# A change to a kernel

A Trainium2 kernel in raw Bass. Each change is traced through the code before it is run; then its result is given, and at the end why.

## The inputs

From the reference program:

~~~python
D_MODEL = 1024
BATCH = 1
SEQ = 512
DEPTH = 1
GRID_W = 64
CTX_LEN = 256
HEAD_DIM = 64
ATT_W = D_MODEL // 2
NA_HEADS = ATT_W // HEAD_DIM
NA_ROWS_MAX = 8
NA_COLS = 16
NA_QCOLS = 16
SG_W = D_MODEL // 4
SG_GROUPS = 4
SG_CHUNK = 128
CV_W = D_MODEL // 4
CV_GROUPS = 4
CV_KERNEL = 31
MIX_W = ATT_W + SG_W + CV_W
N_IN = 3 * ATT_W + 2 * SG_W + 2 * CV_W
D_FF = 256 * ((8 * D_MODEL // 3 + 255) // 256)
FFN_KERNEL = 3
EPS = 1e-6
NEG_INF = -1e30
ATT_HEADS = 8
ATT_WIDTH = ATT_HEADS * HEAD_DIM
CONV_GROUPS = 8
CONV_WIDTH = D_MODEL - ATT_WIDTH
CONV_K = 3
FFN_CONV_K = 3
D_FF_2 = 2816
Q_BLOCK = 128
RMS_EPS = 1e-6
IN_COLS = 3 * ATT_WIDTH + 3 * CONV_WIDTH + 2 * D_MODEL
IN_SPLITS = (ATT_WIDTH, 2 * ATT_WIDTH, 3 * ATT_WIDTH,
             3 * ATT_WIDTH + CONV_WIDTH, 3 * ATT_WIDTH + 2 * CONV_WIDTH,
             3 * ATT_WIDTH + 3 * CONV_WIDTH, 3 * ATT_WIDTH + 3 * CONV_WIDTH + D_MODEL)
_drawn_inputs = setup_inputs
def setup_inputs(seed=0):
    out = dict(first_inputs(seed))
    for name, value in second_inputs(seed + 1).items():
        if name != "x":
            out[name + "_2"] = value
    return out
def setup_inputs(seed=0):
    import zlib
    import numpy as np
    out = dict(_drawn_inputs(seed))
    spreads = {}
    factors = {'norm1_g': 2.992,
     'na_rpb': 4.91,
     'sg_norm_g': 6.116,
     'sg_norm_b': 8.0,
     'sg_b': 3.152,
     'cv_b': 8.0,
     'cv_norm_g': 18.297,
     'cv_norm_b': 40.027,
     'ffn_conv_b': 21.477,
     'norm2_g': 6.006}
    for name, (base, spread) in spreads.items():
        noise = np.random.default_rng([zlib.crc32(name.encode()), seed]).standard_normal(out[name].shape)
        drawn = base * np.exp(spread * noise) if base else spread * noise
        out[name] = __import__('jax').numpy.asarray(drawn.astype(out[name].dtype))
    for name, factor in factors.items():
        out[name] = (out[name] * factor).astype(out[name].dtype)
    return out
~~~

## The kernel

This version passes the check below. Parts that the changes do not touch are left out, as marked.

~~~python
from contextlib import ExitStack
import numpy as np
import concourse.bass as bass
from concourse import mybir
from concourse.alu_op_type import AluOpType as ALU
F32 = mybir.dt.float32
F32R = mybir.dt.float32r
ACT = mybir.ActivationFunctionType
AX = mybir.AxisListType
P = 128
D = 1024
KC = D // P
T = 512
TT = T // P
CTX = 256
CT = CTX // P
HD = 64
HEADS = 8
ATT = HEADS * HD
AC = ATT // P
SG = 256
SC = SG // P
CV = 256
CC = CV // P
TAPS = 31
PAD = TAPS // 2
DFF = 2816
FC = DFF // P
GRID_W = 64
ROWS = T // GRID_W
WIN = 16
SPAN = 32
GROUP = 8
CBLK = GRID_W // WIN
RPB_W = 31
WINDOW = WIN + (ROWS - 1) * RPB_W + SPAN
SPAN_START = [min(max(WIN * b - WIN // 2, 0), GRID_W - SPAN) for b in range(CBLK)]
SPAN_OFFS = sorted({SPAN_START[b] - WIN * b for b in range(CBLK)}, reverse=True)
SCALE = HD ** -0.5
EPS = 1e-6
NEG = -1e30
SLOT = 1024
COLUMN_SIZES = [
# ... lines 44 to 49 left out
COLUMNS = {}
# ... lines 51 to 54 left out
N_COLUMNS = _at
CONST_SIZES = [
# ... lines 57 to 59 left out
CONSTS = {}
# ... lines 61 to 64 left out
N_CONSTS = _at
class Queue:
    def __init__(self, engine, sem):
        self.engine, self.sem, self.count, self.waited = engine, sem, 0, {}
    def wait(self, *after):
        need = {}
        for sem, count in flat(after):
            if count > self.waited.get(sem.num, 0):
                self.waited[sem.num] = count
                need[sem.num] = (sem, count)
        for sem, count in need.values():
            self.engine.wait_ge(sem, count)
    def do(self, step, *after):
        self.wait(*after)
        self.count += 1
        step(self.engine).then_inc(self.sem, 1)
        return (self.sem, self.count)
    def load(self, counter, dst, src, *after):
        self.wait(*after)
        counter[1] += 16
        self.engine.dma_start(dst, src).then_inc(counter[0], 16)
        return (counter[0], counter[1])
def flat(marks):
    out = []
    for m in marks:
        if m is None:
            continue
        out += flat(m) if isinstance(m, list) else [m]
    return out
class Banks:
    def __init__(self, tensors, turning):
        self.tensors, self.free, self.turning, self.at = tensors, [None] * len(tensors), turning, -1
    def take(self):
        self.at = (self.at + 1) % self.turning
        return self.at
class WeightStream:
    RAW, SPLIT = 3, 3
    def __init__(self, order, pauses, raw, hi, lo, counters, sync, act, dve):
        self.pauses = list(pauses)
        self.order, self.raw, self.hi, self.lo, self.counters = order, raw, hi, lo, counters
        self.sync, self.act, self.dve, self.takers = sync, act, dve, {}
        self.raw_free, self.split_free = [None] * self.RAW, [None] * self.SPLIT
        self.arrived, self.ready = {}, {}
        self.loaded = self.prepared = self.n_split = self.next = self.used = 0
        for _ in range(self.RAW):
            self.load_next()
    def load_next(self):
        i = self.loaded
        if i < len(self.order):
            _, src, n, _ = self.order[i]
            slot = i % self.RAW
            dst = self.raw[:, slot, 0:n]
            if len(src.shape) == 3:
                dst = dst.rearrange("p (k n) -> p k n", k=src.shape[1])
            self.arrived[i] = self.sync.load(self.counters[slot], dst, src, self.raw_free[slot])
            self.loaded += 1
    def prepare_next(self):
# ... lines 122 to 137 left out
        self.load_next()
    def prepare_ahead(self):
        while (self.prepared < len(self.order) and self.n_split < self.used + self.SPLIT
               and self.prepared not in self.pauses[:1]):
            self.prepare_next()
    def resume(self):
        if self.prepared in self.pauses[:1]:
            self.pauses.pop(0)
            self.prepare_ahead()
    def next_tile(self, ahead=True):
        if ahead:
            self.prepare_ahead()
        while self.order[self.next][0] != "split":
            self.next += 1
        self.next += 1
        self.used += 1
        return self.ready[self.next - 1]
def two_blocks(nc, io, out):
    with ExitStack() as whole:
        def sb(stack, name, shape, dt=F32):
            return stack.enter_context(nc.sbuf_tensor(name, shape, dt))
        def counter(name):
            return [whole.enter_context(nc.semaphore(name)), 0]
        pe, act, dve, pool, sync = (
            Queue(engine, counter(f"s_{name}")[0])
            for name, engine in (("pe", nc.tensor), ("act", nc.scalar), ("dve", nc.vector), ("pool", nc.gpsimd),
                                 ("sync", nc.sync)))
        def everyone():
            return [(q.sem, q.count) for q in (pe, act, dve, pool)]
        x = sb(whole, "x_res", [P, KC, T])
        h_hi = sb(whole, "h_hi", [P, KC, T], F32R)
        h_lo = sb(whole, "h_lo", [P, KC, T], F32R)
        cols = sb(whole, "cols_sb", [P, N_COLUMNS])
        consts = sb(whole, "consts_sb", [P, N_CONSTS])
# ... lines 172 to 174 left out
        squares = sb(whole, "squares", [P, 2, T])
# ... lines 176 to 183 left out
        bank = [whole.enter_context(nc.psum_tensor(f"bank{b}", [P, T], F32)) for b in range(8)]
        banks = Banks(bank, 6)
        free = banks.free
        NORM_BANKS = (6, 7)
        def col(name, i=0):
            at = COLUMNS[name][0] + i
            return cols[:, at:at + 1]
        def cols_of(name):
            at, n = COLUMNS[name]
            return cols[:, at:at + n]
        def const(name):
            at, n = CONSTS[name]
            return consts[:, at:at + n]
        identity = const("identity")
        SIDE_BY_SIDE = 2
        def blocks_of(name):
            w = io[name]
            n_out, _, kc, _ = w.shape
            sizes = [kc] if kc <= KC else [8, 7, 7]
            return [[("split", w[o, :, sum(sizes[:i]):sum(sizes[:i + 1]), :], n * P, (sum(sizes[:i]), n))
                     for i, n in enumerate(sizes)] for o in range(n_out)]
        def wide_of(name):
            w = io[name]
            return [[("split", w[t, :, :, :], w.shape[2] * w.shape[3], (t * w.shape[2], w.shape[2]))]
                    for t in range(w.shape[0])]
        def in_turn(plans, extra=(), each=0):
            extra, order = list(extra), []
            for tile in (t for tiles in plans for t in tiles):
                order.append(tile)
                order += extra[:each]
                del extra[:each]
            return order + extra
# ... lines 216 to 223 left out
        for half in (range(AC, KC), range(AC)):
            order += [("split", io["w_out"][o, :, half[0]:half[-1] + 1, :], AC * P, (half[0], AC)) for o in range(KC)]
        pauses = [len(order) + 1]
        up = blocks_of("w_ffn_up")
        order += in_turn([up[i] for f in range(FC) for i in (f, FC + f)])
        order += in_turn(blocks_of("w_ffn_down"))
        pauses.append(len(order) + 1)
        order += in_turn(blocks_of("w_qk2") + wide_of("w_v2"))
        order += in_turn(blocks_of("w_conv3"))
        gates, atts, convs = blocks_of("w_gates2"), blocks_of("w_att2"), blocks_of("w_convb2")
        order += in_turn([p for o in range(KC) for p in (gates[o], gates[KC + o], atts[o], convs[o])])
        order += in_turn(blocks_of("w_out2"))
        pauses.append(len(order) + 1)
        up = blocks_of("w_up2")
        order += in_turn([up[i] for f in range(FC) for i in (f, FC + f)])
        order += in_turn(blocks_of("w_down2"))
        silu_c = sb(whole, "silu_c", [P, KC, 2])
        c_in = sync.load(counter("s_c"), silu_c[:, :, :], io["c_cols"])
        x_in = [act.load(counter(f"s_x{i}"), x[:, 2 * i:2 * i + 2, :], io["x"][:, 2 * i:2 * i + 2, :])
                for i in range(KC // 2)]
        cols_in = act.load(counter("s_cols"), cols[:, :], io["cols"])
        consts_in = act.load(counter("s_consts"), consts[:, :], io["consts"])
        stream = WeightStream(order, pauses, raw, w_hi, w_lo, [counter(f"s_raw{i}") for i in range(WeightStream.RAW)],
                              sync, act, dve)
        ones_set = dve.do(lambda e: e.memset(ones[:, :], 1.0))
        def product(e, dst, lhs_hi, lhs_lo, rhs_hi, rhs_lo, first, last):
            e.matmul(dst, lhs_hi, rhs_lo, start=first, stop=False)
            e.matmul(dst, lhs_lo, rhs_hi, start=False, stop=False)
            return e.matmul(dst, lhs_hi, rhs_hi, start=False, stop=last)
        def linear_steps(b, n_tiles, chunks, src_hi, src_lo, src_marks):
            first, last = min(chunks), max(chunks)
            for _ in range(n_tiles):
                s, w_marks, (k0, n) = stream.next_tile()
                for j in range(n):
                    k, w = k0 + j, slice(j * P, (j + 1) * P)
                    mark = pe.do(lambda e: product(e, bank[b][:, :], w_hi[:, s, w], w_lo[:, s, w], src_hi[:, k, :],
                                                   src_lo[:, k, :], k == first, k == last),
                                 w_marks, src_marks[k], free[b] if k == first else None)
                    if j == n - 1:
                        stream.split_free[s] = [mark]
                    yield
            return b, mark
        def finished(steps):
            while True:
                try:
                    next(steps)
                except StopIteration as end:
                    return end.value
        def linear(n_tiles, k_total, src_hi, src_lo, src_marks):
            return finished(linear_steps(banks.take(), n_tiles, range(k_total), src_hi, src_lo, src_marks))
        def linear_side_by_side(k_total, src_hi, src_lo, src_marks):
# ... lines 275 to 277 left out
            for k in range(k_total):
                w = slice(k * P, (k + 1) * P)
                for i, (s, w_marks, _) in enumerate(tiles):
                    b = out_banks[i]
                    marks[i] = pe.do(lambda e: product(e, bank[b][:, :], w_hi[:, s, w], w_lo[:, s, w], src_hi[:, k, :],
                                                       src_lo[:, k, :], k == 0, k == k_total - 1),
                                     w_marks, src_marks[k], free[b] if k == 0 else None)
            for i, (s, _, _) in enumerate(tiles):
                stream.split_free[s] = [marks[i]]
            return list(zip(out_banks, marks))
        def linears(n, k_total, src_hi, src_lo, src_marks):
            yield from linear_side_by_side(k_total, src_hi, src_lo, src_marks)
            for _ in range(n - SIDE_BY_SIDE):
                yield linear(1, k_total, src_hi, src_lo, src_marks)
        def split(value, mark, dst_hi, dst_lo, dst_free=None):
            hi = act.do(lambda e: e.activation(dst_hi, value, ACT.Copy), mark, dst_free)
            lo = dve.do(lambda e: e.tensor_tensor(dst_lo, value, dst_hi.bitcast(F32), ALU.subtract), mark, hi, dst_free)
            return [hi, lo]
        square_free, buffer_free = [None, None], [None, None]
        turn = {"norm": 0, "square": 0, "buffer": 0}
        class Norm:
            def __init__(self, n_tok, total=None):
                self.n_tok, self.total, self.total_mark = n_tok, total, everyone()
                self.waiting, self.seen, self.summed = None, 0, 0
                self.b = NORM_BANKS[turn["norm"] % 2]
                self.at = (turn["norm"] % 2) * TT
                turn["norm"] += 1
            def square(self, v, mark, scale=1.0):
                self.add_waiting()
                first, self.seen = self.seen == 0, self.seen + 1
                if self.total is not None and first:
                    self.total_mark = act.do(lambda e: e.activation(self.total, v, ACT.Square, scale=scale), mark,
                                             self.total_mark)
                    return
                i = turn["square"] % len(square_free)
                turn["square"] += 1
                m = act.do(lambda e: e.activation(squares[:, i, 0:self.n_tok], v, ACT.Square, scale=scale), mark,
                           square_free[i])
                self.waiting = (i, m)
            def add_waiting(self):
                if self.waiting is not None:
                    (i, m), self.waiting = self.waiting, None
                    part = squares[:, i, 0:self.n_tok]
                    if self.total is None:
                        self.sum_over_partitions(part, m, KC)
                        square_free[i] = [self.mark]
                    else:
                        self.total_mark = dve.do(lambda e: e.tensor_tensor(self.total, self.total, part, ALU.add), m,
                                                 self.total_mark)
                        square_free[i] = [self.total_mark]
            def sum_over_partitions(self, part, mark, parts):
                k, nt = self.summed, self.n_tok // P
                self.summed += 1
                def sums(e):
                    for t in range(nt):
                        mm = e.matmul(bank[self.b][:, t:t + 1], part[:, t * P:(t + 1) * P], ones[:, :],
                                      start=(k == 0 and t == 0), stop=(k == parts - 1 and t == nt - 1),
                                      skip_group_check=True)
                    return mm
                self.mark = pe.do(sums, mark, ones_set, free[self.b] if k == 0 else None)
            def end_of_sums(self):
                if self.total is not None and not self.summed:
                    self.sum_over_partitions(self.total, self.total_mark, 2)
                    (i, m), self.waiting = self.waiting, None
                    self.sum_over_partitions(squares[:, i, 0:self.n_tok], m, 2)
                    square_free[i] = [self.mark]
                self.add_waiting()
                stream.resume()
            def factors(self):
                self.end_of_sums()
                nt, b, at = self.n_tok // P, self.b, self.at
                s, f = std[:, at:at + nt], rstd[:, at:at + nt]
                root = act.do(lambda e: e.activation(s, bank[b][:, 0:nt], ACT.Sqrt, scale=1.0 / D, bias=col("eps")),
                              self.mark, cols_in)
                return f, [dve.do(lambda e: e.reciprocal(f, s), root), root]
            def finish(self):
                f, marks = self.factors()
                return self.b, spread(f, marks, self.b)
        def spread(f, marks, b):
            def mm(e):
                for t in range(f.shape[1]):
                    m = e.matmul(bank[b][:, t * P:(t + 1) * P], f[:, t:t + 1].to_broadcast([P, P]), identity,
                                 start=True, stop=True)
                return m
            return pe.do(mm, marks, consts_in)
        def apply_norm(factor_bank, factor_mark, chunk, chunk_marks, n_tok, a_of, b_of, params, dst_hi, dst_lo, dst_free):
            marks, factor = [], bank[factor_bank][:, 0:n_tok]
            lows, last = [], None
            for k in range(KC):
                i = turn["buffer"] % 2
                turn["buffer"] += 1
                src, v, n, a = chunk(k), exact[:, i, 0:n_tok], normed[:, i, 0:n_tok], a_of(k)
                if b_of is None:
                    last = dve.do(lambda e: e.scalar_tensor_tensor(out=v, in0=src, scalar=a, in1=factor, op0=ALU.mult,
                                                                   op1=ALU.mult),
                                  factor_mark, chunk_marks[k], params, buffer_free[i])
                    value, hi = last, act.do(lambda e: e.activation(dst_hi(k), v, ACT.Copy), last, dst_free)
                else:
                    last = dve.do(lambda e: e.tensor_tensor(n, src, factor, ALU.mult),
                                  factor_mark, chunk_marks[k], buffer_free[i])
                    value, hi = modulate(n, last, a, b_of(k), params, i, dst_hi(k), dst_free)
                lows.append((k, i, v, value, hi))
                while len(lows) > (1 if k < KC - 1 else 0):
                    marks.append(low_part(dst_hi, dst_lo, dst_free, *lows.pop(0)))
            free[factor_bank] = [last]
            return marks
        def modulate(n, mark, a, b, params, i, hi_k, dst_free):
            v = exact[:, i, 0:n.shape[-1]]
            value = pool.do(lambda e: e.tensor_scalar(v, n, a, b, ALU.mult, ALU.add), mark, params, buffer_free[i])
            return value, act.do(lambda e: e.activation(hi_k, as_read(n, hi_k), ACT.Identity, scale=a, bias=b),
                                 mark, params, dst_free)
        def low_part(dst_hi, dst_lo, dst_free, k, i, v, value, hi):
            lo = dve.do(lambda e: e.tensor_tensor(dst_lo(k), as_read(v, dst_lo(k)), dst_hi(k).bitcast(F32), ALU.subtract),
                        value, hi, dst_free)
            buffer_free[i] = [value, hi, lo]
            return [hi, lo]
        def as_read(a, like):
            return a if len(like.shape) == 2 else a.rearrange("p (r g c) -> p r g c", g=like.shape[2], c=like.shape[3])
        def flat_chunks(h):
            return lambda k: h[:, k, :]
        def causal_or_centred(src, y, w_col, w0, shifts, mark, y_free, bias=None):
            centre = shifts.index(0)
            w = col(w_col, w0 + centre)
# ... lines 401 to 414 left out
        mod_ctx = sb(ada, "mod_ctx", [P, 2 * KC])
        gain_ctx = sb(ada, "gain_ctx", [P, KC])
        mixer = ExitStack()
        k_loc = sb(mixer, "k_loc", [P, AC, T])
        q_loc = sb(mixer, "q_loc", [P, AC, T])
        k_ctx = sb(mixer, "k_ctx", [P, AC, CTX])
# ... lines 421 to 434 left out
        cv_scratch = sb(mixer, "cv_scratch", [P, CC, T])
# ... lines 436 to 438 left out
        xc = sb(context, "xc", [P, KC, CTX])
        hc_hi = sb(context, "hc_hi", [P, KC, CTX], F32R)
        hc_lo = sb(context, "hc_lo", [P, KC, CTX], F32R)
        silu_c_m = act.do(lambda e: e.activation(silu_c[:, :, :], silu_c[:, :, :], ACT.Silu), c_in)
        ada_marks, junk_free = {}, [None]
        def ada_turned(tile, what, mark):
            half, k = what
            def mm(e):
                for n in range(D // T):
                    m = e.matmul(bank[2 * half + n][0:2, :], silu_c[:, k, :], tile[:, n * T:(n + 1) * T],
                                 start=(k == 0), stop=(k == KC - 1))
                return m
            ada_marks[what] = pe.do(mm, mark, silu_c_m)
            return ada_marks[what]
        def turned_back(half, rows):
            copies = []
            for n, q in ((0, act), (1, dve)):
                src, dst = bank[2 * half + n][0:2, :], rows[0:2, n, :]
                step = (lambda e: e.activation(dst, src, ACT.Copy)) if q is act else (lambda e: e.tensor_copy(dst, src))
                copies.append(q.do(step, ada_marks[half, KC - 1]))
                free[2 * half + n] = [copies[n]]
            def mm(e):
                for j in range(KC):
                    m = e.transpose(bank[4][:, 2 * (half * KC + j):2 * (half * KC + j) + 2],
                                    rows[0:2, j // 4, j % 4 * P:(j % 4 + 1) * P], identity[0:2, 0:2])
                return m
            return pe.do(mm, copies, consts_in)
        cv_mark, cv_taps = [None] * CC, [0] * CC
        pads = [dve.do(lambda e: e.memset(cv_in[:, :, s], 0.0)) for s in (slice(0, PAD), slice(PAD + T, T + 2 * PAD))]
        def conv_taps(n):
            for c, q in ((0, dve), (1, pool)):
                for i in range(cv_taps[c], min(cv_taps[c] + n, TAPS) if cv_mark[c] else 0):
                    src, w, acc = cv_in[:, c, i:i + T], col("cv_w", c * TAPS + i), cv_acc[:, c, :]
                    if i and q is pool:
                        part = squares[:, i % 2, :]
                        m = pool.do(lambda e: e.tensor_scalar(part, src, w, 0.0, ALU.mult, ALU.add), cv_mark[c], square_free[i % 2])
                        cv_mark[c] = pool.do(lambda e: e.tensor_tensor(acc, acc, part, ALU.add), m)
                        square_free[i % 2] = [cv_mark[c]]
                        continue
                    if i == 0:
                        step = lambda e: e.tensor_scalar(acc, src, w, col("cv_b", c), ALU.mult, ALU.add)
                    else:
                        step = lambda e: e.scalar_tensor_tensor(out=acc, in0=src, scalar=w, in1=acc, op0=ALU.mult, op1=ALU.add)
                    cv_mark[c] = q.do(step, cv_mark[c], pads, cols_in)
                if cv_mark[c]:
                    cv_taps[c] = min(cv_taps[c] + n, TAPS)
        def ada_rows(tile, j, mark):
            ada_marks[j] = dve.do(lambda e: e.tensor_tensor_reduce(
                out=ada_products[:, :], in0=tile, in1=silu_row[:, :], scale=1.0, scalar=0.0, op0=ALU.mult, op1=ALU.add,
                accum_out=mod_raw[:, j:j + 1]), mark, silu_row_m, junk_free[0])
            junk_free[0] = ada_marks[j]
            conv_taps(1)
            return ada_marks[j]
        stream.takers = {"ada_turned": ada_turned, "ada_rows": ada_rows}
        norm1 = Norm(T, exact[:, 0, :])
        for k in range(KC):
            norm1.square(x[:, k, :], x_in[k // 2])
            stream.prepare_next()
        for _ in range(2):
            stream.prepare_next()
# ... lines 499 to 515 left out
        xc_in = pool.load(counter("s_xc"), xc[:, :, :], io["ctx"])
# ... lines 517 to 526 left out
        gain_x = dve.do(lambda e: e.scalar_tensor_tensor(out=gain_ctx[:, :], in0=mod_ctx[:, KC:2 * KC], scalar=1.0,
                                                         in1=cols_of("norm1_g"), op0=ALU.add, op1=ALU.mult), mod_x)
        for _ in range(SIDE_BY_SIDE):
            stream.prepare_next()
        def grid_of(a):
            return a.rearrange("p (g r c) -> p r g c", r=ROWS, c=GROUP)
        def rows_of(a):
            return a.rearrange("p (r g c) -> p r g c", r=ROWS, c=GROUP)
        h_marks, lows = [], []
        dst_hi, dst_lo = lambda k: grid_of(h_hi[:, k, :]), lambda k: grid_of(h_lo[:, k, :])
        for k in range(KC):
            value, hi = modulate(x_normed[k], x_normed_marks[k], gain[:, k:k + 1], mod[:, k:k + 1], gain_m, k % 2,
                                 dst_hi(k), None)
            h_marks.append(low_part(dst_hi, dst_lo, None, k, k % 2, exact[:, k % 2, :], value, hi))
        silu_row_m = act.do(lambda e: e.activation(silu_row[:, :], silu_row[:, :], ACT.Silu), row_in)
        cv_products = linears(2 * CC, KC, h_hi, h_lo, h_marks)
        for c in range(CC):
            (ba, ma), (bg, mg) = next(cv_products), next(cv_products)
            dst = cv_in[:, c, PAD:PAD + T]
            sig = act.do(lambda e: e.activation(rows_of(dst), grid_of(bank[bg][:, :]), ACT.Sigmoid), mg)
            cv_mark[c] = dve.do(lambda e: e.tensor_tensor(rows_of(dst), grid_of(bank[ba][:, :]), rows_of(dst), ALU.mult),
                                ma, sig)
            free[bg], free[ba] = [sig], [cv_mark[c]]
            if c == 0:
                norm_ctx = Norm(CTX, cv_scratch[:, 0, 0:CTX])
                for k in range(KC):
                    norm_ctx.square(xc[:, k, :], xc_in)
        stream.prepare_ahead()
        r, m = norm_ctx.finish()
        hc_marks = apply_norm(r, m, lambda k: xc[:, k, :], [xc_in] * KC, CTX, lambda k: gain_ctx[:, k:k + 1],
                              lambda k: mod_ctx[:, k:k + 1], gain_x, flat_chunks(hc_hi), flat_chunks(hc_lo), None)
        sg_vT, sg_vT_marks = cv_scratch, []
        for c in range(SC):
            b, m = linear(1, KC, h_hi, h_lo, h_marks)
            sg_vT_marks.append(act.do(lambda e: e.activation(rows_of(sg_vT[:, c, :]), grid_of(bank[b][:, :]),
                                                             ACT.Gelu_apprx_tanh), m))
            free[b] = [sg_vT_marks[c]]
            conv_taps(1)
        sg_u = []
        for c in range(SC):
            b, m = linear(1, KC, h_hi, h_lo, h_marks)
            sg_u.append(act.do(lambda e: e.activation(rows_of(sg_out[:, c, :]), grid_of(bank[b][:, :]),
                                                      ACT.Gelu_apprx_tanh), m))
            free[b] = [sg_u[c]]
            conv_taps(1)
        sg_v_ready, before = [], None
        for t in range(TT):
            v, b = sg_v[:, t, :], banks.take()
            def turn_over(e):
                for c in range(SC):
                    m = e.transpose(bank[b][:, c * P:(c + 1) * P], sg_vT[:, c, t * P:(t + 1) * P], identity)
                return m
            m = pe.do(turn_over, sg_vT_marks, consts_in, free[b])
            m = act.do(lambda e: e.activation(v, bank[b][:, 0:SG], ACT.Copy, accum_out=stats[:, 0:1]), m, before)
            free[b] = [m]
            m = dve.do(lambda e: e.tensor_scalar(stats[:, 1:2], stats[:, 0:1], 1.0 / SG, None, ALU.mult), m)
            m = dve.do(lambda e: e.tensor_scalar(v, v, stats[:, 1:2], None, ALU.subtract), m)
            m = act.do(lambda e: e.activation(sg_square[:, :], v, ACT.Square, accum_out=stats[:, 2:3]), m)
            m = act.do(lambda e: e.activation(stats[:, 3:4], stats[:, 2:3], ACT.Sqrt, scale=1.0 / SG, bias=col("eps")), m)
            m = dve.do(lambda e: e.reciprocal(stats[:, 4:5], stats[:, 3:4]), m)
            m = dve.do(lambda e: e.scalar_tensor_tensor(out=v, in0=v, scalar=stats[:, 4:5], in1=sg_norm_g, op0=ALU.mult,
# ... lines 588 to 590 left out
        q_marks, k_marks, kc_marks = [None] * AC, [None] * AC, [None] * AC
# ... lines 592 to 594 left out
            def mm(e):
                for rhs_hi, rhs_lo, dst in ((h_hi, h_lo, bank[b][:, :]), (hc_hi, hc_lo, bank[bc][:, 0:CTX])):
                    for k in range(KC):
                        w = slice(k * P, (k + 1) * P)
                        m = product(e, dst, w_hi[:, s, w], w_lo[:, s, w], rhs_hi[:, k, :], rhs_lo[:, k, :], k == 0, k == KC - 1)
                return m
# ... lines 601 to 612 left out
                def mm(e):
                    for j in range(n):
                        k, w = k0 + j, slice(j * ATT, (j + 1) * ATT)
                        m = product(e, bank[vb[t]][:, :], own_hi[:, k, tok], own_lo[:, k, tok], w_hi[:, s, w],
                                    w_lo[:, s, w], k == 0, k == KC - 1)
                    return m
# ... lines 619 to 632 left out
        biased = sb(attention, "biased", [P, len(SPAN_OFFS), HEADS, SPAN // GROUP, ROWS, GROUP])
        rel_in = sync.load(counter("s_rel"), rel[:, :, :], io["rel_rows"], handed)
        sg_done = []
        for c in range(SC):
            b = banks.take()
            def mix(e):
                for t in range(TT):
                    for g in (2 * c, 2 * c + 1):
                        p0 = (g % 2) * 64
                        m = e.matmul(bank[b][p0:p0 + 64, t * P:(t + 1) * P], sg_v[:, t, g * 64:(g + 1) * 64],
                                     sg_wT[:, g, :], start=True, stop=True)
                return m
            m = pe.do(mix, sg_v_ready, sg_in, free[b])
            mixed = bank[b][:, :].rearrange("p (t q) -> p t q", t=TT)
            bias = sg_b[:, c, :].unsqueeze(1).to_broadcast([P, TT, P])
            m = dve.do(lambda e: e.tensor_tensor(mixed, mixed, bias, ALU.add), m)
            m = dve.do(lambda e: e.tensor_tensor(sg_out[:, c, :], bank[b][:, :], sg_out[:, c, :], ALU.mult), m, sg_u[c])
            free[b] = [m]
            sg_done.append(m)
        def take_queries(c, b, m):
            q_marks[c] = act.do(lambda e: e.activation(q_loc[:, c, :], bank[b][:, :], ACT.Copy, scale=SCALE), m)
            free[b] = [q_marks[c]]
        b, m = linear(1, KC, h_hi, h_lo, h_marks)
        take_queries(0, b, m)
        conv_taps(TAPS)
        bias_in = {}
        for h in range(HEADS):
            for v, off in enumerate(SPAN_OFFS):
# ... lines 661 to 663 left out
                rows = bass.AP(rows.tensor, rows.offset, [rows.ap[0], [RPB_W, ROWS], [GROUP, SPAN // GROUP], [1, GROUP]])
                bias_in[v, h] = pool.do(lambda e: e.tensor_tensor(
                    biased[:, v, h, :, :, :].rearrange("p g r c -> p r g c"), rows, hidden, ALU.add),
                    rel_in, consts_in, handed)
        mix_marks = [None] * KC
        probs, probs_t = normed, exact
# ... lines 670 to 675 left out
        def add_gated(o, b, m, gate_at):
            g = mod[:, gate_at + o:gate_at + o + 1]
            x_marks[o] = dve.do(lambda e: e.scalar_tensor_tensor(
                out=x[:, o, :], in0=bank[b][:, :], scalar=g, in1=x[:, o, :], op0=ALU.mult, op1=ALU.add),
                m, mod_rest, x_marks[o])
            free[b] = [x_marks[o]]
        x_marks = [None] * KC
# ... lines 683 to 734 left out
        def scores(i):
# ... lines 736 to 739 left out
            S = bank[u]
            local = S[:, 0:ROWS * SPAN]
            def mm(e):
                e.matmul(local, q, kl, start=True, stop=True)
                return e.matmul(S[:, ROWS * SPAN:T], q, k_ctx[part, c, :], start=True, stop=True)
# ... lines 745 to 754 left out
        def turn_over(i):
            u = i % 2
            B = bank[2 + u]
            def mm(e):
                for n in range(T // P):
                    m = e.transpose(B[:, n * P:(n + 1) * P], probs[:, u, n * P:(n + 1) * P], identity)
                return m
            m = pe.do(mm, normalised[i], free[2 + u])
            probs_free[u] = [m]
            copied[i] = act.do(lambda e: e.activation(probs_t[:, u, :], B[:, :], ACT.Copy), m, probs_t_free[u])
            free[2 + u] = [copied[i]]
# ... lines 766 to 771 left out
            def mm(e):
                for n, v in enumerate(values):
                    m = e.matmul(bank[ob][p0:p0 + HD, b * P:(b + 1) * P], v[:, h * HD:(h + 1) * HD],
                                 probs_t[:, u, n * P:(n + 1) * P], start=(n == 0), stop=(n == len(values) - 1))
                return m
# ... lines 777 to 861 left out
        NZ = sum(T - P * j for j in range(TT))
# ... lines 863 to 881 left out
                def mm(e):
                    for j in range(n):
                        k, w, tok = k0 + j, slice(j * ATT, (j + 1) * ATT), slice(t * P, (t + 1) * P)
                        m = product(e, bank[vb[t]][:, :], h_hi[:, k, tok], h_lo[:, k, tok], w_hi[:, s, w], w_lo[:, s, w],
                                    k == 0, k == KC - 1)
                    return m
# ... lines 888 to 893 left out
        VALUES_BANK, BETWEEN_BANK = NORM_BANKS
# ... lines 895 to 898 left out
                def own_product():
                    return finished(linear_steps(BETWEEN_BANK, 1, range(KC), h_hi, h_lo, h_marks))
# ... lines 901 to 915 left out
        DIAG = [slice(j * P, (j + 1) * P) for j in range(TT)]
        OFF_AT = [T, T + 3 * P, T + 5 * P]
        def off(j, q_from, q_to=TT):
            return slice(OFF_AT[j] + (q_from - j - 1) * P, OFF_AT[j] + (q_to - j - 1) * P)
        PARTS = [(0, slice(0, T), 0), (1, slice(T, T + 3 * P), 0), (1, slice(T + 5 * P, NZ), 3 * P), (2, slice(T + 3 * P, T + 5 * P), 0)]
        def where(columns):
            for n, part, at in PARTS:
                if part.start <= columns.start and columns.stop <= part.stop:
                    return n, slice(columns.start - part.start + at, columns.stop - part.start + at)
# ... lines 925 to 929 left out
            def mm(e):
                for j in range(TT):
                    keys = k2[part, c, j * P:(j + 1) * P]
                    m = e.matmul(bank[0][:, DIAG[j]], keys, q2[part, c, j * P:(j + 1) * P], start=True, stop=True)
                    if j < TT - 1:
                        n, at = where(off(j, j + 1))
                        m = e.matmul(bank[n][:, at], keys, q2[part, c, (j + 1) * P:T], start=True, stop=True)
                return m
# ... lines 938 to 950 left out
        def stick_logarithm(h):
            ss = sp[:, h % 2, :]
            ln_ready[h] = act.do(lambda e: e.activation(ss, ss, ACT.Ln, bias=col("one")), exp_ready[h])
        def stick_softplus(h):
            zz, ss, v = z[:, h % 3, :], sp[:, h % 2, :], h % 2
            m = dve.do(lambda e: e.scalar_tensor_tensor(out=ss, in0=zz, scalar=0.0, in1=ss, op0=ALU.max, op1=ALU.add), ln_ready[h])
            hi = dve.do(lambda e: e.tensor_copy(sp_hi[:, v, :], ss), m, split_sp_free[v])
            lo = dve.do(lambda e: e.tensor_tensor(sp_lo[:, v, :], ss, sp_hi[:, v, :].bitcast(F32), ALU.subtract), hi)
            sp_free[h % 2] = [lo]
            z_ready[h] = [hi, lo]
        def stick_weights(h):
            u, v = h % 3, h % 2
            def add_up(e, dst, minus_what, columns, first, last):
                e.matmul(dst, minus_what, sp_hi[:, v, columns], start=first, stop=False)
                return e.matmul(dst, minus_what, sp_lo[:, v, columns], start=False, stop=last)
# ... lines 966 to 988 left out
            def mm(e):
                for j in range(TT):
                    v = v2[:, j, h * HD:(h + 1) * HD]
                    m = e.matmul(bank[ob][p0:p0 + HD, DIAG[j]], v, z[:, u, DIAG[j]], start=(j == 0), stop=(j == TT - 1),
                                 skip_group_check=True)
                    if j < TT - 1:
                        m = e.matmul(bank[ob][p0:p0 + HD, (j + 1) * P:T], v, z[:, u, off(j, j + 1)], start=False,
                                     stop=False, skip_group_check=True)
                return m
# ... lines 998 to 1020 left out
        merge = ExitStack()
# ... lines 1022 to 1025 left out
        for o in range(KC):
# ... lines 1027 to 1036 left out
            free[ga], free[gc], free[ya], free[yc] = [sa], [sc], [pa], [pc]
            both = dve.do(lambda e: e.tensor_tensor(u, u, y, ALU.add), pa, pc)
            m_marks[o] = split(u, both, m_hi[:, o, :], m_lo[:, o, :], handed)
            work_free[i] = [m_marks[o]]
        def normed_into_x(y_buf, products, gain_name, y_free, next_norm):
            norm, y_marks, marks = Norm(T, exact[:, 0, :]), [], []
            for o, (b, m) in enumerate(products):
                norm.square(bank[b][:, :], m)
                y_marks.append(act.do(lambda e: e.activation(y_buf[:, o, :], bank[b][:, :], ACT.Copy), m, y_free))
                free[b] = [y_marks[o]]
            r, m = norm.finish()
            for k in range(KC):
                y, g = y_buf[:, k, :], col(gain_name, k)
                n = dve.do(lambda e: e.scalar_tensor_tensor(out=y, in0=y, scalar=g, in1=bank[r][:, :], op0=ALU.mult,
                                                            op1=ALU.mult), m, y_marks[k])
                marks.append((pool if k % 2 else dve).do(
                    lambda e: e.tensor_tensor(x[:, k, :], x[:, k, :], y, ALU.add), n, x_marks[k]))
                if next_norm:
                    next_norm.square(x[:, k, :], marks[k])
            free[r] = [n]
            return marks
        y_buf = sb(merge, "y_buf", [P, KC, T])
        norm4 = Norm(T)
        x_marks = normed_into_x(y_buf, linears(KC, KC, m_hi, m_lo, m_marks), "norm_mix_post_2", handed, norm4)
        merge.close()
        branch.close()
        buffer_free[:] = [everyone(), everyone()]
        r, m = norm4.finish()
        h_marks = apply_norm(r, m, lambda k: x[:, k, :], x_marks, T, lambda k: col("norm_ffn_pre_2", k), None, None,
                             flat_chunks(h_hi), flat_chunks(h_lo), (pe.sem, pe.count))
        ffn = ExitStack()
        a_hi = sb(ffn, "a2_hi", [P, FC, T], F32R)
        a_lo = sb(ffn, "a2_lo", [P, FC, T], F32R)
        y_buf = sb(ffn, "y2_buf", [P, KC, T])
        handed = everyone()
        work_free = [[handed], [handed]]
        products = linears(2 * FC, KC, h_hi, h_lo, h_marks)
        for f in range(FC):
# ... lines 1075 to 1082 left out
            work_free[f % 2] = [a_marks[f], m]
        x_marks = normed_into_x(y_buf, (linear(3, FC, a_hi, a_lo, a_marks) for _ in range(KC)), "norm_ffn_post_2",
                                handed, None)
        ffn.close()
        done = counter("s_out")
        for i in range(KC // 2):
            stored = sync.load(done, out[:, 2 * i:2 * i + 2, :], x[:, 2 * i:2 * i + 2, :], x_marks[2 * i + 1])
        sync.wait(stored)
def columns(v):
    return v.reshape(-1, P).T
def tap_columns(w):
    return w.T.reshape(-1, P, w.shape[0]).transpose(1, 0, 2).reshape(P, -1)
def by_feature(v):
    return v.T.reshape(-1, P, v.shape[0]).transpose(1, 0, 2)
def blocks(w):
    k, n = w.shape
    return w.reshape(k // P, P, n // P, P).transpose(2, 1, 0, 3)
def wide(w):
    k, n = w.shape
    per = SLOT // n
    return w.reshape(k // P // per, per, P, n).transpose(0, 2, 1, 3)
def row_and_column(p):
    return p // GROUP % ROWS, p // (GROUP * ROWS) * GROUP + p % GROUP
# ... lines 1106 to 1163 left out
def kernel(**inputs):
    import concourse.bacc as bacc
    from concourse.bass_utils import run_bass_kernel_spmd
    arrays = laid_out({name: np.asarray(v) for name, v in inputs.items()})
    nc = bacc.Bacc("TRN2", target_bir_lowering=False, num_devices=1)
    io = {name: nc.dram_tensor(f"in_{name}", a.shape, mybir.dt.from_np(a.dtype), kind="ExternalInput").ap()
          for name, a in arrays.items()}
    out = nc.dram_tensor("out_x", (P, KC, T), F32, kind="ExternalOutput").ap()
    two_blocks(nc, io, out)
    result = run_bass_kernel_spmd(nc, [{f"in_{name}": a for name, a in arrays.items()}], core_ids=[0])
    got = result.results[0]["out_x"]
    return np.ascontiguousarray(got.transpose(2, 1, 0).reshape(1, T, D))
~~~

## The check

Each version is built for the chip and then run in the instruction-level simulator with its race detector on. The run must end, and the outputs must be finite and agree with the reference within bounds. A version can fail by a data race, a semaphore race, a deadlock, NaN or inf, wrong values, a read of memory that it has not written, or a refusal by the build. The simulator fills memory that was never written with NaN and refuses most reads of bytes that still belong to an earlier tile.

## Change 1, to the kernel above

~~~diff
--- before.py
+++ after.py
@@ -239,12 +239,12 @@
         order += in_turn(blocks_of("w_down2"))
         silu_c = sb(whole, "silu_c", [P, KC, 2])
         c_in = sync.load(counter("s_c"), silu_c[:, :, :], io["c_cols"])
-        x_in = [act.load(counter(f"s_x{i}"), x[:, 2 * i:2 * i + 2, :], io["x"][:, 2 * i:2 * i + 2, :])
-                for i in range(KC // 2)]
-        cols_in = act.load(counter("s_cols"), cols[:, :], io["cols"])
-        consts_in = act.load(counter("s_consts"), consts[:, :], io["consts"])
         stream = WeightStream(order, pauses, raw, w_hi, w_lo, [counter(f"s_raw{i}") for i in range(WeightStream.RAW)],
                               sync, act, dve)
+        x_in = [sync.load(counter(f"s_x{i}"), x[:, 2 * i:2 * i + 2, :], io["x"][:, 2 * i:2 * i + 2, :])
+                for i in range(KC // 2)]
+        cols_in = sync.load(counter("s_cols"), cols[:, :], io["cols"])
+        consts_in = sync.load(counter("s_consts"), consts[:, :], io["consts"])
         ones_set = dve.do(lambda e: e.memset(ones[:, :], 1.0))
         def product(e, dst, lhs_hi, lhs_lo, rhs_hi, rhs_lo, first, last):
             e.matmul(dst, lhs_hi, rhs_lo, start=first, stop=False)
@@ -296,16 +296,19 @@
         square_free, buffer_free = [None, None], [None, None]
         turn = {"norm": 0, "square": 0, "buffer": 0}
         class Norm:
-            def __init__(self, n_tok, total=None):
+            def __init__(self, n_tok, total=None, pairs=None):
                 self.n_tok, self.total, self.total_mark = n_tok, total, everyone()
+                self.pairs, self.pair_free, self.pair = pairs, [everyone()] * 4, []
                 self.waiting, self.seen, self.summed = None, 0, 0
                 self.b = NORM_BANKS[turn["norm"] % 2]
                 self.at = (turn["norm"] % 2) * TT
                 turn["norm"] += 1
             def square(self, v, mark, scale=1.0):
+                if self.pairs is not None:
+                    return self.square_of_pair(v, mark)
                 self.add_waiting()
                 first, self.seen = self.seen == 0, self.seen + 1
-                if self.total is not None and first:
+                if first:
                     self.total_mark = act.do(lambda e: e.activation(self.total, v, ACT.Square, scale=scale), mark,
                                              self.total_mark)
                     return
@@ -314,17 +317,22 @@
                 m = act.do(lambda e: e.activation(squares[:, i, 0:self.n_tok], v, ACT.Square, scale=scale), mark,
                            square_free[i])
                 self.waiting = (i, m)
+            def square_of_pair(self, v, mark):
+                i, self.seen = self.seen % 4, self.seen + 1
+                self.pair.append(act.do(lambda e: e.activation(self.pairs[:, i, :], v, ACT.Square), mark, self.pair_free[i]))
+                if i % 2:
+                    one, other = self.pairs[:, i - 1, :], self.pairs[:, i, :]
+                    m = pool.do(lambda e: e.tensor_tensor(one, one, other, ALU.add), self.pair)
+                    self.sum_over_partitions(one, m, KC // 2)
+                    self.pair_free[i - 1] = self.pair_free[i] = [self.mark]
+                    self.pair = []
             def add_waiting(self):
                 if self.waiting is not None:
                     (i, m), self.waiting = self.waiting, None
                     part = squares[:, i, 0:self.n_tok]
-                    if self.total is None:
-                        self.sum_over_partitions(part, m, KC)
-                        square_free[i] = [self.mark]
-                    else:
-                        self.total_mark = dve.do(lambda e: e.tensor_tensor(self.total, self.total, part, ALU.add), m,
-                                                 self.total_mark)
-                        square_free[i] = [self.total_mark]
+                    self.total_mark = dve.do(lambda e: e.tensor_tensor(self.total, self.total, part, ALU.add), m,
+                                             self.total_mark)
+                    square_free[i] = [self.total_mark]
             def sum_over_partitions(self, part, mark, parts):
                 k, nt = self.summed, self.n_tok // P
                 self.summed += 1
@@ -336,12 +344,11 @@
                     return mm
                 self.mark = pe.do(sums, mark, ones_set, free[self.b] if k == 0 else None)
             def end_of_sums(self):
-                if self.total is not None and not self.summed:
+                if self.pairs is None and not self.summed:
                     self.sum_over_partitions(self.total, self.total_mark, 2)
                     (i, m), self.waiting = self.waiting, None
                     self.sum_over_partitions(squares[:, i, 0:self.n_tok], m, 2)
                     square_free[i] = [self.mark]
-                self.add_waiting()
                 stream.resume()
             def factors(self):
                 self.end_of_sums()
@@ -463,17 +470,16 @@
                                     rows[0:2, j // 4, j % 4 * P:(j % 4 + 1) * P], identity[0:2, 0:2])
                 return m
             return pe.do(mm, copies, consts_in)
-        cv_mark, cv_taps = [None] * CC, [0] * CC
+        cv_mark, cv_taps, taps_done = [None] * CC, [0] * CC, [None]
         pads = [dve.do(lambda e: e.memset(cv_in[:, :, s], 0.0)) for s in (slice(0, PAD), slice(PAD + T, T + 2 * PAD))]
         def conv_taps(n):
             for c, q in ((0, dve), (1, pool)):
                 for i in range(cv_taps[c], min(cv_taps[c] + n, TAPS) if cv_mark[c] else 0):
                     src, w, acc = cv_in[:, c, i:i + T], col("cv_w", c * TAPS + i), cv_acc[:, c, :]
                     if i and q is pool:
-                        part = squares[:, i % 2, :]
-                        m = pool.do(lambda e: e.tensor_scalar(part, src, w, 0.0, ALU.mult, ALU.add), cv_mark[c], square_free[i % 2])
-                        cv_mark[c] = pool.do(lambda e: e.tensor_tensor(acc, acc, part, ALU.add), m)
-                        square_free[i % 2] = [cv_mark[c]]
+                        part = q_loc[:, 2 + i % 2, :]
+                        m = pool.do(lambda e: e.tensor_scalar(part, src, w, 0.0, ALU.mult, ALU.add), cv_mark[c])
+                        cv_mark[c] = taps_done[0] = pool.do(lambda e: e.tensor_tensor(acc, acc, part, ALU.add), m)
                         continue
                     if i == 0:
                         step = lambda e: e.tensor_scalar(acc, src, w, col("cv_b", c), ALU.mult, ALU.add)
@@ -548,13 +554,10 @@
                                 ma, sig)
             free[bg], free[ba] = [sig], [cv_mark[c]]
             if c == 0:
+                stream.prepare_ahead()
                 norm_ctx = Norm(CTX, cv_scratch[:, 0, 0:CTX])
                 for k in range(KC):
                     norm_ctx.square(xc[:, k, :], xc_in)
-        stream.prepare_ahead()
-        r, m = norm_ctx.finish()
-        hc_marks = apply_norm(r, m, lambda k: xc[:, k, :], [xc_in] * KC, CTX, lambda k: gain_ctx[:, k:k + 1],
-                              lambda k: mod_ctx[:, k:k + 1], gain_x, flat_chunks(hc_hi), flat_chunks(hc_lo), None)
         sg_vT, sg_vT_marks = cv_scratch, []
         for c in range(SC):
             b, m = linear(1, KC, h_hi, h_lo, h_marks)
@@ -562,6 +565,11 @@
                                                              ACT.Gelu_apprx_tanh), m))
             free[b] = [sg_vT_marks[c]]
             conv_taps(1)
+            if c == 0:
+                stream.prepare_ahead()
+                r, m = norm_ctx.finish()
+                hc_marks = apply_norm(r, m, lambda k: xc[:, k, :], [xc_in] * KC, CTX, lambda k: gain_ctx[:, k:k + 1],
+                                      lambda k: mod_ctx[:, k:k + 1], gain_x, flat_chunks(hc_hi), flat_chunks(hc_lo), None)
         sg_u = []
         for c in range(SC):
             b, m = linear(1, KC, h_hi, h_lo, h_marks)
@@ -650,7 +658,8 @@
             free[b] = [m]
             sg_done.append(m)
         def take_queries(c, b, m):
-            q_marks[c] = act.do(lambda e: e.activation(q_loc[:, c, :], bank[b][:, :], ACT.Copy, scale=SCALE), m)
+            q_marks[c] = act.do(lambda e: e.activation(q_loc[:, c, :], bank[b][:, :], ACT.Copy, scale=SCALE), m,
+                                taps_done)
             free[b] = [q_marks[c]]
         b, m = linear(1, KC, h_hi, h_lo, h_marks)
         take_queries(0, b, m)
@@ -1049,14 +1058,14 @@
                 y, g = y_buf[:, k, :], col(gain_name, k)
                 n = dve.do(lambda e: e.scalar_tensor_tensor(out=y, in0=y, scalar=g, in1=bank[r][:, :], op0=ALU.mult,
                                                             op1=ALU.mult), m, y_marks[k])
-                marks.append((pool if k % 2 else dve).do(
+                marks.append((pool if k % 3 == 1 else dve).do(
                     lambda e: e.tensor_tensor(x[:, k, :], x[:, k, :], y, ALU.add), n, x_marks[k]))
                 if next_norm:
                     next_norm.square(x[:, k, :], marks[k])
             free[r] = [n]
             return marks
         y_buf = sb(merge, "y_buf", [P, KC, T])
-        norm4 = Norm(T)
+        norm4 = Norm(T, pairs=sb(merge, "square_pairs", [P, 4, T]))
         x_marks = normed_into_x(y_buf, linears(KC, KC, m_hi, m_lo, m_marks), "norm_mix_post_2", handed, norm4)
         merge.close()
         branch.close()
~~~

### Trace

1. The hunks in order.
 - Input loads: `x_in`, `cols_in` and `consts_in` move from the ACT queue to the SP queue, behind the first three weight loads.
 - `Norm.__init__` and `square`: new `pairs`, `pair_free`, `pair`; the `total is None` path goes.
 - `square_of_pair`: ACT squares into four slots, Pool adds two, PE sums with `KC // 2` parts.
 - `add_waiting`: always adds into `total` on DVE.
 - `end_of_sums`: condition changed, trailing `add_waiting` removed.
 - `conv_taps`: Pool scratch moves from `squares[:, i % 2, :]` to `q_loc[:, 2 + i % 2, :]`; `taps_done` added.
 - `prepare_ahead` goes in front of `norm_ctx`; `norm_ctx.finish()` and the `hc` `apply_norm` move into the `sg_vT` loop, after trip c == 0.
 - `take_queries`: waits on `taps_done`.
 - `normed_into_x`: Pool takes k = 1, 4, 7 instead of the odd k.
 - `norm4`: gets `square_pairs` [P, 4, 512], 8 KiB per partition, in `merge`.

2. Loads on SP. Can the queue block? The constructor calls `load_next` three times with `raw_free[slot]` equal to None, so no wait precedes the x loads. Each x pair has its own semaphore, counted to 16, and readers wait on `x_in[k // 2]`, `cols_in`, `consts_in` as before. The Trainium skill says only the full 16 means the data landed; one DMA per semaphore keeps that meaning. Closed: only issue time moves.

3. `Norm` with a total, eight squares. k=0 writes `total` and returns. k=1 writes a squares slot and sets `waiting`. k=2 first adds k=1's part. At k=7 the part of k=6 is added and k=7 stays waiting. `end_of_sums` has `summed == 0`, sums `total` as part 0 of 2, then the waiting slot as part 1 of 2 with stop. The removed `add_waiting` would have found nothing waiting. Closed for all printed callers: `norm1`, `norm_ctx` and the inner norm pass a total, and `norm4` passes pairs. Calls in omitted lines cannot be checked.

4. Pairs. k=0,1 fill slots 0,1 behind `everyone()`; at i=1 Pool waits on both ACT marks, adds in place, and PE waits on Pool. `summed` runs 0..3, start at 0, stop at 3 of `KC // 2` = 4. At k=4 ACT waits on `pair_free[0]`, the PE mark that followed the Pool add, so slot 0 is free; slot 1 has the same mark, and Pool's read of it precedes that PE mark. k=6,7 use slots 2,3 in the same way. Pool operands are fp32 in SBUF, which is legal. With pairs, `end_of_sums` skips the block, leaving `self.mark` from part 3. Closed.

5. After `merge.close()`, can the FFN tensors overwrite `square_pairs` too soon? `handed = everyone()` is taken after `norm4.finish()`, so it covers the last PE read. The total space of `merge` cannot be formed, since its other allocations and those of `branch` are left out.

6. Pool taps in `q_loc`. The removed wait is `square_free[i % 2]`. Trip i=1: `tensor_scalar` waits on `cv_mark[1]`, Pool's own i=0 mark, and writes slot 3. `tensor_tensor` waits on `m`. Trip i=2 waits on the i=1 add and writes slot 2. Trip i=3 rewrites slot 3 after the i=2 add, itself after the i=1 add. Trip 30 is alike. All self-dependencies pass through Pool's semaphore, as the Trainium skill requires between Q7 cores that read one another's partitions. Against queries: `take_queries(0)` writes slot 0 only; `conv_taps(TAPS)` follows it, so slots 2 and 3 later meet the final `taps_done`. Closed, as far as the printed writers of `q_loc` go.

7. Pool/DVE turns in `normed_into_x`: each add waits on `n` and `x_marks[k]`, and the square waits on `marks[k]`. Does `free[r] = [n]` suffice? The last `n` is on DVE and counts all earlier DVE reads of that bank. Closed.

8. Moved `norm_ctx`. Its total is declared `Norm(CTX, cv_scratch[:, 0, 0:CTX])`, bytes 0..1023 of `cv_scratch` chunk 0. Next, `sg_vT, sg_vT_marks = cv_scratch, []`, so `sg_vT[:, 0, :]` covers the same chunk's bytes 0..2047. Is the total already consumed when the Gelu writes it? Before the change, `norm_ctx.finish()` stood before the sg loop: PE's sum was issued ahead of the `linear` whose mark the Gelu waits on.

9. The new order at c == 0:
 - PE: `linear(1, KC, ...)`, giving mark m.
 - ACT: `e.activation(rows_of(sg_vT[:, c, :]), ..., ACT.Gelu_apprx_tanh), m`, writing all 512 columns of chunk 0.
 - `conv_taps(1)`, `prepare_ahead()`.
 - `norm_ctx.finish()`, then `factors`, then `end_of_sums`, with `summed` still 0: `self.sum_over_partitions(self.total, self.total_mark, 2)` reads `cv_scratch[:, 0, 0:256]` on PE.
 The total is still live when the Gelu is issued. No printed call sums it earlier.

10. Does some wait order the two accesses? The PE sum waits on `mark, ones_set, free[self.b]`: `total_mark` is the DVE add of k=6, issued back in the cv loop; `ones_set` is the first memset; `free[self.b]` belongs to a norm bank, 6 or 7, which the Gelu does not release (`banks.take` turns over 0..5). None is the Gelu's ACT mark. The second sum waits on the ACT mark of square k=7, older than the Gelu. In the other direction the Gelu waits only on m, the PE mark of the linear before the sum. So the ACT write and the PE read of columns 0..255 are concurrent after m.

11. Could an unseen line supply the order? `prepare_next` is partly left out; it serves ACT, DVE and the takers. The printed waits on the sum name nothing after the Gelu, and the ada taker on PE would not wait on the Gelu either: it waits on `mark, silu_c_m`. Even a tile split that put PE behind the Gelu would only have it sum Gelu outputs instead of squares, and the context norm would be wrong. No schedule makes the code right by an enforced order.

12. Other uses of that chunk: trip c == 1 writes chunk 1, clear of the total. `hc_marks` is first needed by the later k/v products, which come after the new place.

13. Weighing. The one fault is the reuse of `cv_scratch` chunk 0: the ACT Gelu write and PE's read of `norm_ctx.total` have no semaphore between them. The race detector meets it at that read, before any output is compared; wrong context keys and values would be the next symptom. The remaining hunks close on their own waits. The forecast is a data race in SBUF.

Verdict before the run: it fails with a data race (chance of passing: 3 in 100).

### Result

The version failed with a data race.

~~~text
RaceCondition: Single-core race (core 0)
WRITE(cv_scratch) without proper synchronization with prior op READ(cv_scratch) which is PE instruction #181, but this WRITE is only synchronized with PE instructions through #180.
Prior Instruction I-613 :  PE Matmult wait:S[s_dve]>=44 out=[dt.float32@bank7_set:[[512, 128], [1, 1]]] in=[dt.float32@ones_set:[[1, 128], [1, 1]], dt.float32@cv_scratch_set:[[1024, 128], [1, 128]]] start_tensor_calc=True stop_tensor_calc=False tile_size=(128, 128) tile_position=(0, 0) 
Current Instruction I-587 : ACT Activation wait:S[s_pe]>=61 out=[dt.float32@cv_scratch_set:[[1024, 128], [1, 512]]] in=[dt.float32@bank4_set:[[512, 128], [8, 8], [64, 8], [1, 8]], 0, 1, 0] func=ActivationFunctionType.Gelu_apprx_tanh  update:S[s_act]++1
~~~

## Trying a fix

Steps 8 to 10 found it: I-613, PE #181, reads the total into bank7; Gelu I-587 waits only for `s_pe` 61, PE through #180. The total needs bytes nobody writes before its sum; chunk 1 keeps the moved `finish()`, since its Gelu waits on a later `linear`.

~~~diff
--- before.py
+++ after.py
@@ -556,5 +556,5 @@
             if c == 0:
                 stream.prepare_ahead()
-                norm_ctx = Norm(CTX, cv_scratch[:, 0, 0:CTX])
+                norm_ctx = Norm(CTX, cv_scratch[:, 1, 0:CTX])
                 for k in range(KC):
                     norm_ctx.square(xc[:, k, :], xc_in)
~~~

The Gelu of c == 0 writes chunk 0 only. The Gelu of c == 1 waits on a PE count above both sums of the total, so its write to chunk 1 is ordered. No allocation or count changes. An unprinted user of chunk 1 is the new risk, though `everyone()` covers earlier ones. The pair sums and the taps in `q_loc` have not been reached by the check and could hide a second fault. Chance of passing: 87 in 100.

The patched version failed with a data race.

~~~text
RaceCondition: Single-core race (core 0)
READ(x_res) without proper synchronization with prior op WRITE(x_res) which is Pool instruction #128, but this READ is only synchronized with Pool instructions through #127. The current op is SDMA packets on HWDGE queue of SP (qSPDynamicHW) engines 0,1,2,3,4,5,6,7,8,9,10,11,12,13,14,15 (#296 on engine 0).
Prior Instruction I-11843 :  PL TensorTensor wait:S[s_pool]>=115 out=[dt.float32@x_res_set+2048:[[4096, 128], [1, 512]]] in=[dt.float32@x_res_set+2048:[[4096, 128], [1, 512]], dt.float32@y2_buf_set+2048:[[4096, 128], [1, 512]]] op=AluOpType.add  update:S[s_pool]++1
[cut]
~~~

### A second try, on top of the first

The run passed the place of the first race: that fault is gone and another one that it hid now shows. The message, cut at its end, has an SP DMA reading `x_res` after Pool only through #127, while #128, I-11843, writes it. Offset 2048 over `T` = 512 is chunk 4. The final store of chunks 4 and 5 waits on `x_marks[2 * i + 1]`, that is mark 5. With `k % 2`, Pool had every odd chunk, and its mark also covered the even one, because its add waits on a DVE `n` issued after the even add. The line `pool if k % 3 == 1` puts chunk 4 on Pool and chunk 5 on DVE, and mark 5 waits for nothing of Pool's chunk 4. The store must wait on both marks of its pair. Doing this at the store keeps the new division of the adds and no longer rests on which engine had which chunk.

~~~diff
--- before.py
+++ after.py
@@ -1096,5 +1096,5 @@
         done = counter("s_out")
         for i in range(KC // 2):
-            stored = sync.load(done, out[:, 2 * i:2 * i + 2, :], x[:, 2 * i:2 * i + 2, :], x_marks[2 * i + 1])
+            stored = sync.load(done, out[:, 2 * i:2 * i + 2, :], x[:, 2 * i:2 * i + 2, :], x_marks[2 * i:2 * i + 2])
         sync.wait(stored)
 def columns(v):
~~~

`flat` unpacks the list slice, so each store waits on the marks of both chunks it reads; chunk 4's Pool add is now named. The marks were issued before the stores, so no deadlock arises, and `done` still reaches 64. The other printed readers of `x` use the mark of their own chunk. This race stood at the last step, so little beside value comparison and the stores remains unseen. Chance of passing: 94 in 100.

The patched version passed the check.

The runs confirm both repairs: the last version passes the whole check, though it was not run on a chip. The two patches together cure both faults. The total's new place keeps the moved `finish()`, and each store now waits on both chunks that it reads, so nothing of the change is given up. That chunk 1 of `cv_scratch` has no other live user rested partly on left-out lines. No run tested the pair sums or the new tap scratch alone.

## Why change 1 failed

Two rules decide the case, both from the code's waits. A buffer that stands in for two values may be rewritten only behind the last reader of the first. In the passing kernel `finish()` stood before the loop, so PE's sum preceded the `linear` whose mark the Gelu waits on.

A reader of two chunks needs an order after both writers. With the odd chunks on Pool, one mark covered the pair through the DVE `n`. With `k % 3 == 1` one mark still covers every pair but chunks 4 and 5: chunks 2 and 3 are both added on DVE, and in the first and last pair the Pool add is the later one.

A chip would be exposed too (not run): the Trainium skill says that engines run in parallel and synchronize only through semaphores. The sum could read Gelu outputs instead of squares, and the store could read chunk 4 before Pool has added to it.

The trace in hindsight. The forecast before the first run was right; steps 8 to 10 decided it.

Step 7 is false where it ends "Closed": it checks the squares and the bank, but not the final store, which waited on the DVE mark of chunk 5 while Pool wrote chunk 4. Step 13 is false in "The one fault" and "The remaining hunks close on their own waits": the first try's run met this second race.

Step 13's "meets it at that read" is also false: the detector reported the later ACT write, I-587.

The result settles the question of step 11 about a hidden wait. Steps 3, 5, 6 and 11 leaned partly on left-out lines.

To carry over. When a reduction's finish is moved past code that writes a scratch alias, check that the new writer waits for the last reader of the running total. When work is redistributed between engines, recheck every consumer that waits on fewer marks than the writes it reads, and find the order that covers the rest.
